# A change to a kernel

A Trainium2 kernel in raw Bass. Each change is traced through the code before it is run; then its result is given, and at the end why.

## The inputs

From the reference program:

~~~python
D_MODEL = 1024
BATCH = 1
SEQ = 512
DEPTH = 1
SB_HEADS = 8
SB_HEAD_DIM = 64
SB_WIDTH = SB_HEADS * SB_HEAD_DIM
SB_BLOCK = 128
GDN_HEADS = 4
GDN_HEAD_DIM = 128
GDN_WIDTH = GDN_HEADS * GDN_HEAD_DIM
GDN_CHUNK = 64
CONV_K = 4
EPS = 1e-6
SPLIT_SIZES = (3 * SB_WIDTH, SB_WIDTH, 3 * GDN_WIDTH, GDN_WIDTH, GDN_HEADS, GDN_HEADS, D_MODEL, D_MODEL)
N_IN = 3 * SB_WIDTH + SB_WIDTH + 3 * GDN_WIDTH + GDN_WIDTH + 2 * GDN_HEADS + 2 * D_MODEL
DIFF_HEADS = 4
DIFF_HEAD_DIM = 64
DIFF_WIDTH = DIFF_HEADS * 2 * DIFF_HEAD_DIM
FOX_HEADS = 8
FOX_HEAD_DIM = 64
FOX_WIDTH = FOX_HEADS * FOX_HEAD_DIM
MIX_WIDTH = DIFF_WIDTH + FOX_WIDTH
IN_COLS = 3 * DIFF_WIDTH + 3 * FOX_WIDTH + FOX_HEADS
D_FF = 4 * D_MODEL
N_BUCKETS = 32
MAX_DISTANCE = 128
Q_BLOCK = 128
NEG = -1e30
_drawn_inputs = setup_inputs
def setup_inputs(seed=0):
    out = dict(first_inputs(seed))
    for name, value in second_inputs(seed + 1).items():
        if name != "x":
            out[name + "_2"] = value
    return out
def setup_inputs(seed=0):
    import zlib
    import numpy as np
    out = dict(_drawn_inputs(seed))
    spreads = {}
    factors = {'b_f_2': 39.216, 'lam_q1_2': 26.158, 'lam_k1_2': 2.782, 'lam_q2_2': 8.0, 'lam_k2_2': 8.0}
    for name, (base, spread) in spreads.items():
        noise = np.random.default_rng([zlib.crc32(name.encode()), seed]).standard_normal(out[name].shape)
        drawn = base * np.exp(spread * noise) if base else spread * noise
        out[name] = __import__('jax').numpy.asarray(drawn.astype(out[name].dtype))
    for name, factor in factors.items():
        out[name] = (out[name] * factor).astype(out[name].dtype)
    return out
~~~

## The kernel

This version passes the check below. Parts that the changes do not touch are left out, as marked.

~~~python
import numpy as np
import concourse.bass as bass
from concourse import mybir
F32 = mybir.dt.float32
F32R = mybir.dt.float32r
BF16 = mybir.dt.bfloat16
ALU = mybir.AluOpType
ACT = mybir.ActivationFunctionType
AXX = mybir.AxisListType.X
P = 128
T, D = 512, 1024
NT, KT = T // P, D // P
KB = 1024
# ... lines 14 to 22 left out
def tile_bank(r, tile):
    return FIRST_BANKS[r][tile] if tile < 4 else tile % 2
SLABS_A = 0
SLABS_MERGE = 32
SLABS_BRANCH = 48
SLABS_OUT = 56
SLABS_B = 64
SLABS_OUT2 = 88
SLABS_UP = 96
# ... lines 32 to 38 stand in the diff
def bucket(dist, n_buckets=32, max_distance=128):
    exact = n_buckets // 2
    d = np.maximum(dist, 1).astype(np.float32)
# ... lines 42 to 62 left out
class Memory:
    def __init__(self, nc):
# ... lines 65 to 67 left out
        def at(name, address, shape, dt=F32):
            return nc.alloc_sbuf_tensor_at(name, shape, dt, offset=address, align_bytes=4).ap()
        self.hT = at("hT", cursor, [P, 2, KT, T], F32R)
# ... lines 71 to 86 left out
        r4 = cursor + (self.ring_at - cursor) % 512
# ... lines 88 to 113 left out
        self.banks = [nc.alloc_psum_tensor(f"bank{b}", [P, T], F32).ap() for b in range(8)]
        self.stage = at("stage", r4, [P, P])
        self.lam_v = [at(f"lam{n}", r4 + 1024 + 256 * n, [P, 64]) for n in range(4)]
        self.scr = at("norm_scratch", r4 + 2 * KB, [P, NT, D])
# ... lines 118 to 141 left out
        raw_a = off[0]
# ... lines 143 to 149 left out
        sums = off[0] + 7 * 2 * KB
        self.sbuf = [take(f"s{n}", [P, T]) for n in range(10)]
        self.stick_wT = (at("stick_wT0", sums, [P, 8, P]), at("stick_wT1", r4, [P, 32, P]))
        self.raw_tiles = [self.cin[:, n, 3:3 + T] for n in range(3)] + [self.rawsb[:, n, :] for n in range(4)] + [self.rawg]
        self.sig_gd = at("sig_gd", raw_a, [P, 8, T])
# ... lines 155 to 161 stand in the diff
        off[0] += 8 * KB
        self.rawb = take("rawb", [P, 6, T])
        self.cum = take("cum", [P, 4, T])
# ... lines 165 to 171 left out
        self.fox_v = at("fox_v", self.consts_at + 6 * 512, [P, T])
        self.qk_b = [take(f"qk{n}", [P, 2, T], F32R) for n in range(4)]
        self.bbuf = [take(f"b{n}", [P, T]) for n in range(8)]
# ... lines 175 to 179 left out
        self.scr4 = at("norm_scratch4", base + 12 * KB, [P, NT, D])
    def slab_k8(self, s):
        return self.ring[:, s].rearrange("p two (k n) -> p two k n", k=8)
    def slab_k2(self, s):
        return self.ring[:, s].rearrange("p two (k n) -> p two k n", k=2)
STICK_UNITS = ((0, 1), (2,), (3,))
# ... lines 186 to 191 stand in the diff
    return 4 * (t_ % 2) if h == 0 else 16 * (t_ % 2) + 4 * i
def stick_parts(u):
    at = 0
    for t_ in STICK_UNITS[u]:
        yield t_, at, at + (t_ + 1) * P
        at += (t_ + 1) * P
class Signals:
    def __init__(self, nc):
        one = nc.alloc_semaphore
        def four(name):
            return [one(f"{name}{n}") for n in range(4)]
        def two(name):
            return [one(f"{name}{n}") for n in range(2)]
        self.filled, self.slab_hi, self.slab_lo, self.slab_done = four("filled"), four("slab_hi"), four("slab_lo"), four("slab_done")
        self.x_in, self.rows_in, self.wab_in, self.mats_in, self.small_in = four("x_in"), one("rows_in"), one("wab_in"), one("mats_in"), one("small_in")
        self.skew_out, self.skew_in, self.x_again, self.post_in, self.forget_in = (
            one("skew_out"), one("skew_in"), one("x_again"), one("post_in"), one("forget_in"))
        self.memsets, self.cols_T, self.cols = one("memsets"), one("cols_T"), one("cols")
        self.n_sq, self.n_rstd, self.n_scaled = one("n_sq"), one("n_rstd"), one("n_scaled")
        self.n_T, self.hT_hi, self.hT_lo = one("n_T"), one("hT_hi"), one("hT_lo")
        self.small_dve, self.small_act, self.small_pe = one("small_dve"), one("small_act"), one("small_pe")
        self.w_zero = one("w_zero")
        self.tile_a = two("tile_a")
        self.delta_ps = one("delta_ps")
        self.decay_in, self.decay_exp, self.decay_diff = one("decay_in"), one("decay_exp"), one("decay_diff")
        self.g_out = one("g_out")
        self.conv = one("conv")
        self.q_sig, self.k_sig, self.v_sig, self.g_sig, self.sbg_sig = one("q_sig"), one("k_sig"), one("v_sig"), one("g_sig"), one("sbg_sig")
        self.q_dve, self.k_dve, self.v_dve, self.g_dve, self.sbg_dve = one("q_dve"), one("k_dve"), one("v_dve"), one("g_dve"), one("sbg_dve")
        self.q_sq, self.k_norm, self.k_gate = one("q_sq"), one("k_norm"), one("k_gate")
        self.gram_set, self.bk_kd, self.qg = one("gram_set"), one("bk_kd"), one("qg")
        self.diag, self.steps = one("diag"), one("steps")
        self.inv, self.lev_c, self.lev_ps, self.lev_y, self.lev_zero = one("inv"), one("lev_c"), one("lev_ps"), one("lev_y"), one("lev_zero")
        self.state_ps, self.state, self.w_set = one("state_ps"), one("state"), one("w_set")
        self.o_sum, self.o_dve, self.o_act, self.ogd_lo = one("o_sum"), one("o_dve"), one("o_act"), one("ogd_lo")
        self.sb_qk, self.sb_T, self.sb_v = one("sb_qk"), one("sb_T"), one("sb_v")
        self.sb_z, self.sb_wT, self.sb_av = two("sb_z"), two("sb_wT"), two("sb_av")
        self.sb_act, self.sb_w, self.sb_l, self.sb_x = two("sb_act"), two("sb_w"), two("sb_l"), two("sb_x")
        self.osb_dve, self.osb_hi = one("osb_dve"), one("osb_hi")
        self.mg_sig, self.mg_min = one("mg_sig"), one("mg_min")
        self.branch, self.br_hi = one("branch"), one("br_hi")
# ... lines 233 to 242 stand in the diff
        self.out = one("out_stored")
def v4(x):
    return x.rearrange("p (c f) -> p c f", c=4)
# ... lines 246 to 249 left out
def chunk(x, c):
    return x[:, c * P:(c + 1) * P]
def by_level(x, l):
    return x.rearrange("p (cb two w) -> p cb two w", two=2, w=1 << l)
def sync_program(nc, t, out, m, s):
    sp = nc.sync
    w1, w2 = t["w_in"], t["w_in_2"]
    def rows_of_x(j):
        sp.dma_start(m.x1[:, j, :], t["x"][0, j * P:(j + 1) * P, :]).then_inc(s.x_in[j], 16)
    def begin(n):
        if n >= 4:
            sp.wait_ge(s.slab_lo[n % 4], n // 4)
# ... lines 262 to 265 left out
    def tall(n, low, high, c0, high_k0):
        begin(n)
        sp.dma_start(raw_k8(n)[:, 0:4, :], columns(low, c0, 0)).then_inc(s.filled[n % 4], 16)
        sp.dma_start(raw_k8(n)[:, 4:8, :], columns(high, c0, high_k0)).then_inc(s.filled[n % 4], 16)
    def wide(n, w, k0, c0):
        begin(n)
        rows = w[0].rearrange("(k p) n -> p k n", p=P)
        slot = m.raw_ring[:, n % 4, :].rearrange("p (k n) -> p k n", k=2)
        for j in range(2):
            sp.dma_start(slot[:, j, :], rows[:, k0 + j, c0:c0 + 512]).then_inc(s.filled[n % 4], 16)
# ... lines 276 to 311 left out
    for n in range(8):
# ... lines 313 to 318 left out
        if n == 5:
            for q in range(4):
                sp.wait_ge(s.slab_done[q], (SLABS_BRANCH + 4 + q) // 4 + 1)
# ... lines 322 to 327 left out
    def sums_for(i):
        if i == 0:
            sp.wait_ge(s.cum_out, 16)
        if i > 1:
            sp.wait_ge(s.f_dve[0], 16 * (i - 2) + 13)
# ... lines 333 to 344 stand in the diff
            sums_for(2)
    for n in range(8):
        half, kk = divmod(n, 4)
        wide(SLABS_OUT2 + n, t["w_out_2"], 2 * kk if half else OUT2_K[kk], half * 512)
# ... lines 349 to 360 left out
    sp.wait_ge(s.out, 16 * 2 * NT)
def tensor_program(nc, m, s):
    pe = nc.tensor
    banks, mat = m.banks, m.mat
    ident = mat["ident"]
    class Tall:
        def __init__(self, slab, tiles, bank_free, done=0):
            self.slab, self.tiles, self.bank_free, self.at = slab, tiles, bank_free, 24 * done
        def to(self, end):
            while self.at < end:
                tile, term = divmod(self.at, 24)
                k, part = divmod(term, 3)
                n, bank = self.slab + tile, banks[tile % 2]
                if term == 0:
                    pe.wait_ge(s.slab_lo[n % 4], n // 4 + 1)
                    self.bank_free(tile)
                a, b = PARTS[part]
                p = pe.matmul(bank, m.slab_k8(n % 4)[:, a, k, :], m.hT[:, b, k, :], start=term == 0, stop=term == 23)
                if term == 23:
                    p.then_inc(s.slab_done[n % 4], 1)
                self.at += 1
        def rest(self):
            self.to(24 * self.tiles)
    def norm_transposes(scr, r, half):
        pe.wait_ge(s.n_scaled, 4 * r + 2 * half + 2)
        if half:
            pe.wait_ge(s.hT_lo, 16 * r + 8)
        for k in range(KT):
            o = banks[NORM_BANKS[r][half][k // 2]][:, HALF * (k % 2):HALF * (k % 2) + HALF]
            for j in range(2):
                p = pe.transpose(chunk(o, j), scr[:, 2 * half + j, k * P:(k + 1) * P], ident)
            if k % 2:
                p.then_inc(s.n_T, 1)
    def half_first(r, slab):
        f = slice(HALF, 2 * HALF)
        n, bank = slab, banks[tile_bank(r, 0)]
        for k in range(KT):
            pe.wait_ge(s.hT_hi, 16 * r + 8 + k + 1)
            for a in range(2):
                pe.matmul(bank[:, f], m.slab_k8(n % 4)[:, a, k, :], m.hT[:, 0, k, f], start=k == 0 and a == 0, stop=False)
        for k in range(KT):
            pe.wait_ge(s.hT_lo, 16 * r + 8 + k + 1)
            p = pe.matmul(bank[:, f], m.slab_k8(n % 4)[:, 0, k, :], m.hT[:, 1, k, f], start=False, stop=k == KT - 1)
        p.then_inc(s.slab_done[n % 4], 1)
    def half_tiles(r, slab, half, tiles=(0, 1, 2, 3)):
        f = slice(HALF * half, HALF * half + HALF)
        for tile in tiles:
            n, bank = slab + tile, banks[tile_bank(r, tile)]
            if half == 0:
                pe.wait_ge(s.slab_lo[n % 4], n // 4 + 1)
            for k in range(KT):
                if tile == 0:
                    pe.wait_ge(s.hT_lo, 16 * r + 8 * half + max(k + 1, 2))
                for part, (a, b) in enumerate(PARTS):
# ... lines 415 to 420 stand in the diff
                p = pe.matmul(acc[0:64, :], w[:, k, :], m.hT[:, b, k, :], start=k == 0 and b == 0, stop=k == KT - 1 and b == 1)
        return p
    def narrow_rows(sums, acc):
        for j in range(NT):
# ... lines 425 to 428 left out
    for _ in range(14):
        pe.matmul(banks[3], zeros[:, 0:P], zeros, start=True, stop=True)
    pe.wait_ge(s.rows_in, 16 * 6)
    pe.transpose(banks[2][:, 0:73], m.stage[0:73, :], ident[0:73, 0:73]).then_inc(s.cols_T, 1)
# ... lines 433 to 438 left out
    def tile_a_free(first):
        def wait(tile):
            if (first + tile) // 2:
                pe.wait_ge(s.tile_a[tile % 2], (first + tile) // 2)
        return wait
    tiles = Tall(SLABS_A, 8, tile_a_free(0), 4)
# ... lines 445 to 465 left out
    def delta_gate_rows():
        pe.wait_ge(s.cols, 2)
        pe.transpose(banks[4][0:16, 0:P], m.gcum.rearrange("p h c -> p (h c)"), ident).then_inc(s.cols_T, 1)
# ... lines 469 to 537 left out
        pe.matmul(chunk(banks[7], c), S, chunk(qg, c), start=True, stop=False)
# ... lines 539 to 549 left out
    qc, kc, vn, La, Lb, pa, pb, _, _, sgate = m.sbuf
# ... lines 551 to 559 left out
    def stick_z(i, u):
        for h in range(2):
            hp = slice(64 * h, 64 * h + 64)
# ... lines 563 to 577 left out
    def stick_av(i, pair):
# ... lines 579 to 583 left out
        for j in range(3, 2 - top, -1):
            for h in range(2):
                hp, v0 = slice(64 * h, 64 * h + 64), j * P + 64 * h
                low, high = stick_place(i, h, top - 1) + j - 4 + top, stick_place(i, h, top) + j - 3 + top
                if j > 3 - top:
                    o, weights = banks[4][hp, (top - 1) * P:(top + 1) * P], m.stick_wT[h][:, low:high + 1:high - low, :]
                else:
                    o, weights = banks[4][hp, top * P:(top + 1) * P], m.stick_wT[h][:, high, :]
# ... lines 592 to 596 left out
        tiles = Tall(SLABS_A + 8 * (i + 1), 8, tile_a_free(8 * (i + 1)))
# ... lines 598 to 662 left out
    tiles = Tall(SLABS_MERGE, 16, merge_free)
# ... lines 664 to 718 left out
    for c in range(8):
        n = SLABS_BRANCH + c
        ba, bb = banks[2 - 2 * (c % 2)], banks[3 - 2 * (c % 2)]
        pe.wait_ge(s.slab_lo[n % 4], n // 4 + 1)
# ... lines 723 to 726 left out
        for bank, src, k0 in ((ba, m.osb, 0), (bb, m.ogd, 4)):
# ... lines 728 to 730 left out
        p.then_inc(s.slab_done[n % 4], 1)
    def half_slab(n, src, kk, half_banks, rows, first, last, order=(0, 1, 2, 3), ready=lambda j: None):
# ... lines 733 to 740 left out
    def half_by_tokens(slab, src, half_banks, scr, r):
        for pair in range(2):
            for q in range(4):
                n = slab + q
                w = m.slab_k2(n % 4)
                if pair == 0:
                    pe.wait_ge(s.slab_lo[n % 4], n // 4 + 1)
# ... lines 748 to 756 left out
                if pair == 1:
                    p.then_inc(s.slab_done[n % 4], 1)
    def next_halves(slab, scr, r):
        half_tiles(r, slab, 0)
        norm_transposes(scr, r, 1)
        half_first(r, slab)
        half_tiles(r, slab, 1, (1, 2, 3))
    for q in range(4):
        n = SLABS_OUT + q
        pe.wait_ge(s.slab_lo[n % 4], n // 4 + 1)
        pe.wait_ge(s.branch, 4 * (8 if q == 3 else 6))
        for p in half_slab(n, m.merged, 2 * q, (4, 5, 6, 7), (0, 1), q == 0, q == 3):
# ... lines 769 to 788 stand in the diff
        if j < 3:
            pe.matmul(banks[7][0:8, (j + 1) * P:T].rearrange("p (c f) -> p c f", f=P), m.fl[:, j, :],
                      mat["ones"].unsqueeze(1).broadcast_to([P, 3 - j, P]), start=False, stop=False, skip_group_check=True)
# ... lines 792 to 825 stand in the diff
                p = pe.matmul(banks[pair[n][part]][:, 0:w], qd[hp, a, t_ * P:w], kd2[hp, b, 0:w], start=k == 0, stop=k == 2)
                if k == 2:
                    p.then_inc(s.d_ps[n], 1)
    def diff_z(i, n, r, part, pair):
        t_ = DIFF_T[n][r]
# ... lines 831 to 839 stand in the diff
            p = pe.matmul(banks[pair[n][part]][:, 0:w], qd[hp, a, t_ * P:w], kd2[hp, b, 0:w], start=k == 0, stop=k == 2)
        p.then_inc(s.d_ps[n], 1)
    def diff_rows_T(i, n, r, pair):
        t_ = DIFF_T[n][r]
        pe.wait_ge(s.d_w[n], 10 * i + 5 * r + 5)
        for c in range(t_ + 1):
            p = pe.transpose(chunk(banks[pair[n][0]], c), chunk(diff_rows[2 * n], c), ident)
        p.then_inc(s.d_ps[n], 1)
    def diff_av(i, n, r, pair):
# ... lines 849 to 855 stand in the diff
        for c in range(4):
            p = pe.transpose(chunk(banks[bank], c), chunk(od, c), ident)
        p.then_inc(s.d_mT, 1)
# ... lines 859 to 866 stand in the diff
        for k, (a, b) in enumerate(PARTS):
            for h in range(2):
                hp = slice(64 * h, 64 * h + 64)
                pe.matmul(banks[6 + h][:, 0:w], qf[hp, a, t_ * P:w], kf[hp, b, 0:w], start=k == 0, stop=k == 2)
        for h in range(2):
            pe.matmul(banks[6 + h][:, t_ * P:w], m.ident_b, m.causal_b, start=False, stop=True, skip_group_check=True).then_inc(s.f_ps[h], 1)
    def fox_rows_T(i, h, t_):
        pe.wait_ge(s.f_dve[h], 16 * i + 4 * t_ + 4)
        for c in range(t_ + 1):
            p = pe.transpose(chunk(banks[6 + h], t_ - c if h else c), chunk(fox_rows[h], c), ident)
        p.then_inc(s.f_ps[h], 1)
# ... lines 878 to 938 stand in the diff
    class HeadsOut:
        def __init__(self):
            self.at = 0
            pe.wait_ge(s.d_mix, 3)
            pe.wait_ge(s.f_mix, 3)
            self.steps = self.every()
        def copied(self, j):
            if j < 2:
                pe.wait_ge(s.tile_b[j], 12)
        def every(self):
            for q in range(4):
                n = SLABS_OUT2 + q
                pe.wait_ge(s.slab_lo[n % 4], n // 4 + 1)
                for p in half_slab(n, m.mix, OUT2_K[q], (0, 1, 2, 3), (0, 1) if q < 2 else (0,), q == 0, False, (2, 3, 0, 1), self.copied):
                    yield p
                if q < 2:
                    p.then_inc(s.slab_done[n % 4], 1)
        def to(self, end):
            while self.at < end:
                next(self.steps)
# ... lines 959 to 967 stand in the diff
    tiles.to(11)
    diff_z(i, 1, 0, 0, last_pairs)
    diff_z(i, 0, 0, 1, last_pairs)
    tiles.to(14)
    diff_z(i, 1, 0, 1, last_pairs)
# ... lines 973 to 1014 left out
    pe.wait_ge(s.f_mix, 4)
    for q in (2, 3):
# ... lines 1017 to 1019 left out
        p.then_inc(s.slab_done[n % 4], 1)
    half_by_tokens(SLABS_OUT2 + 4, m.mix, (4, 5, 6, 7), m.scr3, 2)
    next_halves(SLABS_UP, m.scr3, 2)
    for c in range(4, 32):
        n = SLABS_UP + c
        pe.wait_ge(s.slab_lo[n % 4], n // 4 + 1)
# ... lines 1026 to 1029 left out
        p.then_inc(s.slab_done[n % 4], 1)
    for half in range(2):
# ... lines 1032 to 1035 left out
        for c in range(16 - 4 * half):
# ... lines 1037 to 1040 left out
            pe.wait_ge(s.slab_lo[n % 4], n // 4 + 1)
# ... lines 1042 to 1046 left out
            p.then_inc(s.slab_done[n % 4], 1)
    for j, slabs in ((0, (0, 1)), (1, (0, 1)), (0, (2, 3)), (1, (2, 3)), (2, (0, 1, 2, 3)), (3, (0, 1, 2, 3))):
        for q in slabs:
# ... lines 1050 to 1052 left out
            if j == 0:
                pe.wait_ge(s.u_lo[q], 8)
                pe.wait_ge(s.slab_lo[n % 4], n // 4 + 1)
# ... lines 1056 to 1060 left out
def scalar_program(nc, t, m, s):
    act = nc.scalar
    banks = m.banks
    def split(n):
        q = n % 4
        act.wait_ge(s.filled[q], 32 * (n // 4 + 1))
        if n >= 4:
            act.wait_ge(s.slab_done[q], n // 4)
        act.copy(m.ring[:, q, 0, :], m.raw_ring[:, q, :]).then_inc(s.slab_hi[q], 1)
    def norm_squares(r, j, src, scr, col):
        act.activation(scr[:, j, :], src[:, j, :], ACT.Square, accum_out=m.stat[:, col + j:col + j + 1]).then_inc(s.n_sq, 1)
# ... lines 1072 to 1114 left out
    def tile_a(g, early=False):
        n, b = g % 8, g % 2
        slab = SLABS_A + g
# ... lines 1118 to 1158 left out
    def delta_k_norm(i):
        ks = m.k_stat
# ... lines 1161 to 1211 left out
    def delta_out(i, slab=None):
# ... lines 1213 to 1218 left out
        act.activation(tmp, banks[5], ACT.Ln, bias=m.eps_q, scale=1.0 / P).then_inc(s.o_act, 1)
# ... lines 1220 to 1224 left out
    qc, kc, vn, La, Lb, pa, pb, _, _, sgate = m.sbuf
# ... lines 1226 to 1298 left out
    def merge_tile(n):
        slab = SLABS_MERGE + n
# ... lines 1301 to 1303 left out
        act.wait_ge(s.slab_done[slab % 4], slab // 4 + 1)
        if n == 4:
            act.wait_ge(s.steps, 120)
# ... lines 1307 to 1352 left out
    for c in range(8):
        split(SLABS_BRANCH + c + 2)
        act.wait_ge(s.branch, 4 * c + 3)
        act.copy(m.merged[:, 0, c, :], m.mtmp[:, c % 2, 0, :]).then_inc(s.br_hi, 1)
    def row_squares(r, j, half, bank, scr):
        f = slice(512 * half, 512 * half + 512)
        act.activation(scr[:, j, f], banks[bank], ACT.Square, accum_out=m.stat[:, 8 + 3 * j + half:9 + 3 * j + half]).then_inc(s.r_sq[half], 1)
    def norm_scale(r, j, scr):
        act.wait_ge(s.n_rstd, 2 * (4 * r + j + 1))
        act.activation(scr[:, j, :], m.x1[:, j, :], ACT.Copy, scale=m.stat[:, 4 + j:5 + j]).then_inc(s.n_scaled, 1)
    def residual(r, slab, lo_banks, hi_banks, scr, split_next, weight):
        act.wait_ge(s.slab_done[(slab - 1) % 4], (slab - 1) // 4 + 1)
# ... lines 1365 to 1381 left out
        act.wait_ge(s.slab_done[(slab + 3) % 4], (slab + 3) // 4 + 1)
        row_squares(r, 3, 1, hi_banks[3], scr)
        split(split_next + 3)
        for j in range(2, NT):
            act.wait_ge(s.row_added, 8 * r + 2 * j + 2)
            norm_squares(r + 1, j, m.x1, scr, 4)
        norm_high(r + 1, 1, weight)
    for n in range(SLABS_OUT + 2, SLABS_OUT + 8):
        split(n)
# ... lines 1391 to 1428 stand in the diff
            act.wait_ge(s.d_mT, i)
# ... lines 1430 to 1447 stand in the diff
        st = m.stat[:, 8 * n + 2 * part:8 * n + 2 * part + 2]
        act.wait_ge(s.d_max[n], 8 * i + 4 * r + 2 * part + 2)
        act.activation(sc, sc, ACT.Exp, bias=st[:, 0:1], accum_out=st[:, 1:2]).then_inc(s.d_act[n], 1)
    def diff_p(i, n, r, bank):
        w = (DIFF_T[n][r] + 1) * P
        act.wait_ge(s.d_ps[n], 8 * i + 4 * r + 3)
        act.copy(diff_rows[2 * n][:, 0:w], banks[bank][:, 0:w]).then_inc(s.d_act[n], 1)
    def diff_square(i, n, r):
        t_ = DIFF_T[n][r]
        act.wait_ge(s.d_o[n], 2 * i + r + 1)
        act.activation(diff_rows[2 * n][:, 0:P], chunk(od, t_), ACT.Square, accum_out=m.stat[:, 24 + t_:25 + t_]).then_inc(s.d_act[n], 1)
    def diff_mix(i, bank):
        act.wait_ge(s.d_mT, i + 1)
        act.copy(m.mix[:, 0, i, :], banks[bank]).then_inc(s.d_mhi, 1)
# ... lines 1462 to 1466 left out
    def fox_p(i, h, t_):
        w = (t_ + 1) * P
        act.wait_ge(s.f_ps[h], 9 * i + 2 * t_ + 2)
        dst = m.fox_wT[:, 3 - t_, 4 - t_:5, :] if h else m.fox_wT[:, t_, 0:t_ + 1, :]
        act.copy(dst.rearrange("p c f -> p (c f)"), banks[6 + h][:, 0:w]).then_inc(s.f_act[h], 1)
    def fox_mix(i):
# ... lines 1473 to 1527 stand in the diff
    diff_exp(i, 0, 0, 0)
    diff_exp(i, 0, 0, 1)
# ... lines 1530 to 1563 left out
    act.wait_ge(s.f_mix, 4)
# ... lines 1565 to 1567 left out
    def split_u(c):
        q = c % 4
        if c >= 4:
            n = SLABS_DOWN + c - 4
            act.wait_ge(s.slab_done[n % 4], n // 4 + 1)
        k0 = 2 * (c % 16)
        act.copy(m.ring_u[:, q, 0, :], m.u[:, k0:k0 + 2, :].rearrange("p a b -> p (a b)")).then_inc(s.u_hi[q], 1)
    for c in range(32):
# ... lines 1576 to 1578 left out
        act.wait_ge(s.slab_done[n % 4], n // 4 + 1)
        act.activation(m.u[:, c, :], banks[tile_bank(2, c)], ACT.Relu).then_inc(s.relu[c % 2], 1)
# ... lines 1581 to 1596 left out
    for j in range(NT):
# ... lines 1598 to 1602 left out
        act.activation(st[:, 1:2], st[:, 1:2], ACT.Ln, scale=1.0 / D, bias=st[:, 2:3]).then_inc(s.r_rstd, 1)
        act.wait_ge(s.r_rstd, 2 * (8 + j) + 1)
        act.activation(st[:, 2:3], st[:, 1:2], ACT.Exp, scale=-0.5).then_inc(s.r_rstd, 1)
def vector_program(nc, t, m, s):
    dve = nc.vector
    banks, mat = m.banks, m.mat
    ident = mat["ident"]
    stat = m.stat
    def norm_scale(r, j, src, scr, col):
        dve.wait_ge(s.n_rstd, 2 * (4 * r + j + 1))
        dve.tensor_scalar(scr[:, j, :], src[:, j, :], stat[:, col + j:col + j + 1], None, ALU.mult).then_inc(s.n_scaled, 1)
    def norm_low(r, half, weight):
        f = slice(HALF * half, HALF * half + HALF)
        for k in range(KT):
            src = banks[NORM_BANKS[r][half][k // 2]][:, HALF * (k % 2):HALF * (k % 2) + HALF]
            dve.wait_ge(s.hT_hi, 16 * r + 8 * half + 2 * (k // 2) + 2)
            dve.scalar_tensor_tensor(m.hT[:, 1, k, f], src, weight[:, k:k + 1], m.hT[:, 0, k, f].bitcast(F32),
                                     ALU.mult, ALU.subtract).then_inc(s.hT_lo, 1)
# ... lines 1621 to 1637 left out
        at = 12 * i + 4 * n
# ... lines 1639 to 1659 left out
    dve.tensor_copy(m.ahead_b, mat["ahead"]).then_inc(s.small_dve, 1)
# ... lines 1661 to 1668 left out
    dve.tensor_scalar(m.late, mat["after"], NEG, None, ALU.mult)
# ... lines 1670 to 1689 left out
    dve.tensor_scalar(m.front, mat["after"], NEG, -NEG, ALU.mult, ALU.add)
# ... lines 1691 to 1712 left out
    def delta_keys(i):
        ks = m.k_stat
# ... lines 1715 to 1801 left out
    qc, kc, vn, La, Lb, pa, pb, _, _, sgate = m.sbuf
# ... lines 1803 to 1811 left out
        at = 3 * i + u
# ... lines 1813 to 1922 left out
    for c in range(8):
# ... lines 1924 to 1926 left out
        dve.wait_ge(s.slab_done[n % 4], n // 4 + 1)
# ... lines 1928 to 1940 left out
    def row_weight(r, j, half, bank, weight):
        dve.wait_ge(s.r_sq[half], 4 * r + j + 1)
        dve.tensor_tensor(banks[bank], banks[bank], weight[:, 512 * half:512 * half + 512], ALU.mult).then_inc(s.row_scaled, 1)
    def row_add(r, j, lo_bank, hi_bank):
# ... lines 1945 to 1947 left out
        for half, bank in enumerate((lo_bank, hi_bank)):
            f = slice(512 * half, 512 * half + 512)
            dve.scalar_tensor_tensor(m.x1[:, j, f], banks[bank], st[:, 2:3], m.x1[:, j, f], ALU.mult, ALU.add).then_inc(s.row_added, 1)
# ... lines 1951 to 1979 left out
    dve.wait_ge(s.small_act, 14)
    dve.scalar_tensor_tensor(m.fl, fz, 0.0, fe, ALU.min, ALU.subtract).then_inc(s.small_dve, 1)
# ... lines 1982 to 1989 stand in the diff
            dve.wait_ge(done, 4 * i + 2 * (n % 3) + 1)
            dve.scalar_tensor_tensor(dst[:, 1, :], m.rawb[:, n, :], scale, dst[:, 0, :].bitcast(F32), ALU.mult, ALU.subtract).then_inc(done, 1)
    def diff_max(i, n, r, part, bank):
        w = (DIFF_T[n][r] + 1) * P
        mx = stat[:, 8 * n + 2 * part:8 * n + 2 * part + 1]
        at = 8 * i + 4 * r + 2 * part
# ... lines 1996 to 2007 left out
        at = 10 * i + 5 * r
# ... lines 2009 to 2019 left out
    def diff_o(i, n, r, bank):
        dve.wait_ge(s.d_ps[n], 8 * i + 4 * r + 4)
        dve.tensor_copy(chunk(od, DIFF_T[n][r]), banks[bank][:, 0:P]).then_inc(s.d_o[n], 1)
    def diff_norm(i):
        dve.wait_ge(s.d_rstd, 2 * (i + 1))
        for t_ in range(NT):
            dve.scalar_tensor_tensor(chunk(od, t_), chunk(od, t_), stat[:, 24 + t_:25 + t_], m.sg_bc, ALU.mult, ALU.mult).then_inc(s.d_n, 1)
    def diff_mix(i, bank):
        dve.wait_ge(s.d_mhi, i + 1)
        dve.tensor_tensor(m.mix[:, 1, i, :], banks[bank], m.mix[:, 0, i, :].bitcast(F32), ALU.subtract).then_inc(s.d_mix, 1)
# ... lines 2030 to 2032 left out
        at = 16 * i + 4 * t_
# ... lines 2034 to 2048 left out
    def fox_mix(i):
        dve.wait_ge(s.f_mhi, i + 1)
        dve.tensor_tensor(m.mix[:, 1, 4 + i, :], banks[6], m.mix[:, 0, 4 + i, :].bitcast(F32), ALU.subtract).then_inc(s.f_mix, 1)
# ... lines 2052 to 2162 left out
def gpsimd_program(nc, m, s):
    pool = nc.gpsimd
    mat, stat = m.mat, m.stat
    def split(n):
        q = n % 4
        pool.wait_ge(s.slab_hi[q], n // 4 + 1)
        pool.tensor_tensor(m.ring[:, q, 1, :], m.raw_ring[:, q, :], m.ring[:, q, 0, :].bitcast(F32), ALU.subtract).then_inc(s.slab_lo[q], 1)
    def rstd(dst, n, ready, value, done, before):
        w = dst.shape[1]
        pool.wait_ge(ready, value)
# ... lines 2173 to 2242 left out
    delta_level(i, 5)
    split(n + 4)
    delta_level(i, 6)
# ... lines 2246 to 2260 stand in the diff
    split(SLABS_OUT2 + 6)
    split(SLABS_OUT2 + 7)
    residual(1, SLABS_UP)
    for n in range(SLABS_UP + 4, SLABS_END):
        split(n)
    for j in range(NT):
        st = stat[:, 8 + 3 * j:11 + 3 * j]
        pool.wait_ge(s.r_sq[0], 8 + j + 1)
        pool.tensor_scalar(st[:, 2:3], st[:, 0:1], 1.0 / D, EPS, ALU.mult, ALU.add).then_inc(s.row_sum, 1)
# ... lines 2270 to 2297 left out
~~~

## The check

Each version is built for the chip and then run in the instruction-level simulator with its race detector on. The run must end, and the outputs must be finite and agree with the reference within bounds. A version can fail by a data race, a semaphore race, a deadlock, NaN or inf, wrong values, a read of memory that it has not written, or a refusal by the build. The simulator fills memory that was never written with NaN and refuses most reads of bytes that still belong to an earlier tile. The race detector takes semaphore waits and drains, with what follows from them, as order. Queue order serves between TensorE's matmuls and transposes, except in the row-tile case below; on another engine it does not order a compute instruction's write after an earlier compute instruction's read, whatever the distance. It also counts as data races, when nothing orders them, two engines on one PSUM bank and 32-partition quadrant, reads included; two matmuls from different row tiles of one tiling mode into one bank and quadrant; and two Pool instructions in which different Q7 cores both read or both write the same 16 partitions, the cores being counted from each operand's start partition. A wait on an engine's compute instruction covers its earlier compute instructions. Most reads of SBUF or PSUM bytes last written under another tensor's name are refused, padding included.

## Change 1, to the kernel above

~~~diff
--- before.py
+++ after.py
@@ -32,7 +32,9 @@
 SLABS_DOWN = 128
 SLABS_END = 160
 A_COLS = [2048, 2560, 3072, 0, 512, 1024, 1536, 3584]
-B_COLS = [0, 512, 1024, 1536, 2048, 2560]
+B_COLS = [0, 512, 1536, 2048]
+B_RAW = [0, 1, 3, 4]
+VALUES, FORGET_VALUES = 0, 8
 MERGE0 = 4104
 OUT2_K = (0, 4, 2, 6)
 PARTS = ((0, 0), (0, 1), (1, 0))
@@ -155,7 +157,8 @@
         self.merged = at("merged", raw_a + 16 * KB + 512, [P, 2, 8, T], F32R)
         self.mtmp = at("mtmp", raw_a + 48 * KB + 512, [P, 2, 2, T])
         self.post1 = at("post1", r4, [P, D])
-        self.scr2 = at("norm_scratch2", r4 + 12 * KB, [P, NT, D])
+        self.scr2 = at("norm_scratch2", raw_a + 48 * KB + 512, [P, NT, D])
+        self.v_rows = at("v_rows", r4 + 16 * KB, [P, 8, T])
         self.bias_w = at("bias_w", r4 + 32 * KB, [P, 4, T])
         off[0] = r4
         self.mix = take("mix", [P, 2, 8, T], F32R)
@@ -186,6 +189,8 @@
 STICK_COLS = (3 * P, 3 * P, 4 * P)
 def delta_done(i):
     return 5 + 4 * (i - 1) if i else 0
+def first_tile(i):
+    return 8 + 4 * i if i else 4
 def stick_place(i, h, t_):
     if t_ == 1:
         return stick_place(i, h, 0) + 1
@@ -233,10 +238,10 @@
         self.half_done, self.r_sq, self.r_rstd = one("half_done"), two("r_sq"), one("r_rstd")
         self.row_sum, self.row_scaled, self.row_added = one("row_sum"), one("row_scaled"), one("row_added")
         self.tile_b = two("tile_b")
-        self.d_qk, self.d_T, self.d_v = one("d_qk"), one("d_vT"), one("d_v")
+        self.d_qk, self.v_ps = one("d_qk"), one("v_ps")
         self.d_ps, self.d_act, self.d_max, self.d_w, self.d_o = two("d_ps"), two("d_act"), two("d_max"), two("d_w"), two("d_o")
         self.d_rstd, self.d_n, self.d_mT, self.d_mhi, self.d_mix = one("d_rstd"), one("d_n"), one("d_mT"), one("d_mhi"), one("d_mix")
-        self.f_qk, self.f_vT, self.f_v = one("f_qk"), one("f_vT"), one("f_v")
+        self.f_qk = one("f_qk")
         self.cum_out, self.f_c, self.f_ps, self.f_dve, self.f_act = one("cum_out"), two("f_c"), two("f_ps"), two("f_dve"), two("f_act")
         self.f_mhi, self.f_mix = one("f_mhi"), one("f_mix")
         self.relu, self.u_sq, self.u_hi, self.u_lo = two("relu"), one("u_sq"), four("u_hi"), four("u_lo")
@@ -333,12 +338,15 @@
             sp.wait_ge(s.f_dve[1], 16 * (i - 2) + 13)
         sp.dma_start(m.cum[:, 2 * (i % 2):2 * (i % 2) + 2, :], m.cums[2 * i:2 * i + 2, :].partition_broadcast(P)).then_inc(s.f_c[i % 2], 16)
     for n in range(24):
-        i, c = divmod(n, 6)
-        tall(SLABS_B + n, w2, w2, B_COLS[c] + i * P, 4)
-        if n == 10:
+        if n // 4 in (VALUES // 4, FORGET_VALUES // 4):
+            wide(SLABS_B + n, w2, 2 * (n % 4), 1024 if n < 4 else 2560)
+        else:
+            i = 0 if n < 8 else n // 4 - 2
+            tall(SLABS_B + n, w2, w2, B_COLS[n % 4] + i * P, 4)
+        if n == 12:
             sp.wait_ge(s.small_dve, 29)
             sp.dma_start(m.cums, m.cumT).then_inc(s.cum_out, 16)
-        if n == 11:
+        if n == 13:
             sums_for(0)
             sums_for(1)
         if n == 20:
@@ -415,6 +423,38 @@
                     p = pe.matmul(bank[:, f], m.slab_k8(n % 4)[:, a, k, :], m.hT[:, b, k, f], start=k == 0 and part == 0, stop=k == 7 and part == 2)
             if half == 1:
                 p.then_inc(s.slab_done[n % 4], 1)
+    def value_products(bank, slab, j, ks, parts, first, last, ready=lambda k: None, release=False):
+        for k in ks:
+            n = slab + k // 2
+            pe.wait_ge(s.slab_lo[n % 4], n // 4 + 1)
+            ready(k)
+            for a, b in parts:
+                p = pe.matmul(bank, m.hT[:, b, k, j * P:(j + 1) * P], m.slab_k2(n % 4)[:, a, k % 2, :],
+                              start=first and k == 0 and (a, b) == parts[0], stop=last and k == KT - 1 and (a, b) == parts[-1])
+                yield p
+            if release and k % 2:
+                p.then_inc(s.slab_done[n % 4], 1)
+    def first_values(slab, scr):
+        def low(at):
+            def wait(k):
+                pe.wait_ge(s.hT_lo, at + max(k + 1, 2))
+            return wait
+        def high(k):
+            pe.wait_ge(s.hT_hi, 24 + k + 1)
+        bank = [banks[tile_bank(1, j)] for j in range(4)]
+        for _ in value_products(bank[0], slab, 0, range(KT), PARTS, True, True, low(16)):
+            pass
+        for p in value_products(bank[1], slab, 1, range(KT), PARTS, True, True):
+            pass
+        p.then_inc(s.v_ps, 2)
+        norm_transposes(scr, 1, 1)
+        for _ in value_products(bank[2], slab, 2, range(KT), ((0, 0), (1, 0)), True, False, high):
+            pass
+        for p in value_products(bank[2], slab, 2, range(KT), ((0, 1),), False, True, low(24)):
+            pass
+        p.then_inc(s.v_ps, 1)
+        for _ in value_products(bank[3], slab, 3, range(KT), PARTS, True, True, release=True):
+            pass
     def narrow(w, acc):
         for k in range(KT):
             for b in range(2):
@@ -769,20 +809,41 @@
             pass
         p.then_inc(s.slab_done[n % 4], 1)
     half_by_tokens(SLABS_OUT + 4, m.merged, (0, 1, 2, 3), m.scr2, 1)
-    next_halves(SLABS_B, m.scr2, 1)
+    first_values(SLABS_B, m.scr2)
     def tile_b_free(first):
         def wait(tile):
-            if (first + tile) // 2:
-                pe.wait_ge(s.tile_b[tile % 2], (first + tile) // 2)
+            pe.wait_ge(s.tile_b[tile % 2], (first + tile) // 2)
         return wait
-    tiles = Tall(SLABS_B, 6, tile_b_free(0), 4)
-    tiles.to(98)
+    class ValuesAhead:
+        def __init__(self):
+            self.at, self.tall = 0, Tall(SLABS_B + 12, 4, tile_b_free(12))
+            self.steps = self.every()
+        def every(self):
+            free = tile_b_free(FORGET_VALUES)
+            for j in range(NT):
+                free(j)
+                for p in value_products(banks[j % 2], SLABS_B + FORGET_VALUES, j, range(KT), PARTS, True, True, release=j == NT - 1):
+                    yield p
+                if j < NT - 1:
+                    p.then_inc(s.v_ps, 1)
+        def to(self, end):
+            while self.at < min(end, 24 * NT):
+                next(self.steps)
+                self.at += 1
+            if end >= 24 * NT:
+                for _ in self.steps:
+                    pass
+                self.tall.to(end - 24 * NT)
+        def rest(self):
+            self.to(48 * NT)
+    tiles = Tall(SLABS_B + 4, 4, tile_b_free(4))
+    tiles.to(16)
     pe.wait_ge(s.small_dve, 24)
     narrow(m.wf_s, banks[2]).then_inc(s.small_pe, 1)
-    tiles.to(111)
+    tiles.to(32)
     pe.wait_ge(s.small_dve, 26)
     narrow_rows(m.f_sums, banks[6]).then_inc(s.small_pe, 1)
-    tiles.to(138)
+    tiles.to(60)
     pe.wait_ge(s.small_dve, 28)
     for j in range(NT):
         p = pe.matmul(banks[7][0:8, j * P:(j + 1) * P], m.fl[:, j, :], mat["upper"], start=j == 0, stop=j == 3, skip_group_check=True)
@@ -792,34 +853,24 @@
     p.then_inc(s.small_pe, 1)
     tiles.rest()
     qd, kd2, qf, kf = m.qk_b
-    vd, od, *diff_rows = m.bbuf[:6]
-    vf, fox_rows = m.fox_v, m.bbuf[6:]
+    od, diff_rows = m.bbuf[1], m.bbuf[2:6]
+    fox_rows = m.bbuf[6:]
     DIFF_T = ((3, 0), (2, 1))
     pairs = ((2, 3), (4, 5))
     last_pairs = ((4, 4), (5, 5))
-    def diff_v_rows(i, pair):
+    def diff_bank_free(i):
         if i:
             pe.wait_ge(s.d_mix, i)
         else:
             pe.wait_ge(s.small_dve, 29)
-        pe.wait_ge(s.tile_b[0], 3 * i + 2)
-        for c in range(4):
-            p = pe.transpose(chunk(banks[pair[0][0]], c), m.rawb[:, 2, c * P:(c + 1) * P], ident)
-        p.then_inc(s.d_T, 1)
-    def fox_v_rows(i):
-        if i:
-            pe.wait_ge(s.f_mix, i)
-        pe.wait_ge(s.tile_b[1], 3 * i + 3)
-        for c in range(4):
-            p = pe.transpose(chunk(banks[6], c), m.rawb[:, 5, c * P:(c + 1) * P], ident)
-        p.then_inc(s.f_vT, 1)
     def diff_z_pair(i, n, r, pair):
         t_ = DIFF_T[n][r]
         w = (t_ + 1) * P
         pe.wait_ge(s.d_qk, 4 * i + 4)
-        pe.wait_ge(s.d_v, i + 1)
         if r:
             pe.wait_ge(s.d_o[n], 2 * i + 1)
+        else:
+            diff_bank_free(i)
         for k, (a, b) in enumerate(PARTS):
             for part in range(2):
                 hp = slice(64 * part, 64 * part + 64)
@@ -831,9 +882,10 @@
         w, hp = (t_ + 1) * P, slice(64 * part, 64 * part + 64)
         if part == 0:
             pe.wait_ge(s.d_qk, 4 * i + 4)
-            pe.wait_ge(s.d_v, i + 1)
             if r:
                 pe.wait_ge(s.d_o[n], 2 * i + 1)
+            else:
+                diff_bank_free(i)
         if pair[n][0] == pair[n][1] and part:
             pe.wait_ge(s.d_max[n], 8 * i + 4 * r + 1)
         for k, (a, b) in enumerate(PARTS):
@@ -849,7 +901,7 @@
         t_ = DIFF_T[n][r]
         pe.wait_ge(s.d_act[n], 8 * i + 4 * r + 3)
         for c in range(t_ + 1):
-            p = pe.matmul(banks[pair[n][1]][:, 0:P], chunk(diff_rows[2 * n], c), chunk(vd, c), start=c == 0, stop=c == t_)
+            p = pe.matmul(banks[pair[n][1]][:, 0:P], chunk(diff_rows[2 * n], c), chunk(m.v_rows[:, i, :], c), start=c == 0, stop=c == t_)
         p.then_inc(s.d_ps[n], 1)
     def diff_mix(i, bank):
         pe.wait_ge(s.d_n, 4 * (i + 1))
@@ -859,8 +911,8 @@
     def fox_z(i, t_):
         w = (t_ + 1) * P
         pe.wait_ge(s.f_qk, 4 * i + 4)
-        if t_ == 0:
-            pe.wait_ge(s.f_v, i + 1)
+        if t_ == 0 and i:
+            pe.wait_ge(s.f_mix, i)
         if 4 * i + t_:
             pe.wait_ge(s.f_act[0], 8 * i + 2 * t_)
             pe.wait_ge(s.f_act[1], 8 * i + 2 * t_)
@@ -878,61 +930,62 @@
     def fox_av(i):
         pe.wait_ge(s.f_act[0], 8 * (i + 1))
         pe.wait_ge(s.f_act[1], 8 * (i + 1))
+        if i == 0:
+            tile_b_free(FORGET_VALUES + NT)(0)
+            tile_b_free(FORGET_VALUES + NT)(1)
         for c in range(4):
             o = banks[6][:, c * P:T].rearrange("p (t f) -> p t f", f=P)
             for h in range(2):
                 hp, v0 = slice(64 * h, 64 * h + 64), c * P + 64 * h
                 weights = m.fox_wT[:, 0:4 - c, 4 - c, :][:, ::-1] if h else m.fox_wT[:, c:4, c, :]
-                p = pe.matmul(o[hp], vf[:, v0:v0 + 64], weights, start=c == 0, stop=c == 3, skip_group_check=True)
+                p = pe.matmul(o[hp], m.v_rows[:, 4 + i, v0:v0 + 64], weights, start=c == 0, stop=c == 3, skip_group_check=True)
                 if c == 3:
                     p.then_inc(s.f_ps[h], 1)
     for i in range(3):
-        tiles = Tall(SLABS_B + 6 * (i + 1), 6, tile_b_free(6 * (i + 1)))
-        tiles.to(1)
-        diff_v_rows(i, pairs)
-        tiles.to(16)
-        fox_v_rows(i)
-        tiles.to(19)
+        tiles = Tall(SLABS_B + first_tile(i + 1), 4, tile_b_free(first_tile(i + 1))) if i else ValuesAhead()
+        def upto(place):
+            tiles.to(place * 2 // 3 if i else place * 4 // 3)
+        upto(19)
         diff_z_pair(i, 1, 0, pairs)
         diff_z_pair(i, 0, 0, pairs)
         fox_z(i, 0)
-        tiles.to(31)
+        upto(31)
         fox_rows_T(i, 0, 0)
-        tiles.to(34)
+        upto(34)
         fox_rows_T(i, 1, 0)
-        tiles.to(51)
+        upto(51)
         diff_rows_T(i, 1, 0, pairs)
-        tiles.to(54)
+        upto(54)
         diff_rows_T(i, 0, 0, pairs)
         fox_z(i, 1)
-        tiles.to(58)
+        upto(58)
         diff_av(i, 1, 0, pairs)
-        tiles.to(63)
+        upto(63)
         diff_av(i, 0, 0, pairs)
         fox_rows_T(i, 1, 1)
         fox_rows_T(i, 0, 1)
-        tiles.to(64)
-        tiles.to(69)
+        upto(64)
+        upto(69)
         diff_z_pair(i, 1, 1, pairs)
         diff_z_pair(i, 0, 1, pairs)
         fox_z(i, 2)
-        tiles.to(86)
+        upto(86)
         fox_rows_T(i, 0, 2)
-        tiles.to(91)
+        upto(91)
         fox_rows_T(i, 1, 2)
-        tiles.to(97)
-        tiles.to(102)
+        upto(97)
+        upto(102)
         fox_z(i, 3)
-        tiles.to(109)
+        upto(109)
         diff_rows_T(i, 1, 1, pairs)
         diff_rows_T(i, 0, 1, pairs)
-        tiles.to(116)
+        upto(116)
         diff_av(i, 0, 1, pairs)
         fox_rows_T(i, 1, 3)
         diff_av(i, 1, 1, pairs)
-        tiles.to(122)
+        upto(122)
         fox_rows_T(i, 0, 3)
-        tiles.to(128)
+        upto(128)
         fox_av(i)
         diff_mix(i, 4)
         tiles.rest()
@@ -959,9 +1012,6 @@
                 self.at += 1
     i = 3
     tiles = HeadsOut()
-    tiles.to(1)
-    diff_v_rows(i, last_pairs)
-    fox_v_rows(i)
     tiles.to(10)
     diff_z(i, 0, 0, 0, last_pairs)
     fox_z(i, 0)
@@ -1391,38 +1441,52 @@
     act.wait_ge(s.post_in, 16)
     residual(0, SLABS_OUT + 4, (4, 5, 6, 7), (0, 1, 2, 3), m.scr2, SLABS_B, m.aprew_col)
     def tile_b(g):
-        n, b, i = g % 6, g % 2, g // 6
+        n, b, i = B_RAW[g % 4], g % 2, max(g // 4 - 2, 0)
         slab = SLABS_B + g
-        if g > 1:
+        if g not in (7, 8, 9):
             split(slab + 2)
+        if g == 7:
+            for ahead in range(2, 5):
+                split(slab + ahead)
         act.wait_ge(s.slab_done[slab % 4], slab // 4 + 1)
         if i:
             if n in (0, 1):
                 act.wait_ge(s.d_qk, 4 * (i - 1) + 2 * n + 2)
-            elif n == 2:
-                act.wait_ge(s.d_T, i)
-            elif n in (3, 4):
+            else:
                 act.wait_ge(s.f_qk, 4 * (i - 1) + 2 * (n - 2))
-            else:
-                act.wait_ge(s.f_vT, i)
         act.copy(m.rawb[:, n, :], banks[tile_bank(1, g)]).then_inc(s.tile_b[b], 1)
+    def values_b(first, j):
+        h0, last = (4, SLABS_B + FORGET_VALUES) if first else (0, SLABS_B)
+        if j == 3:
+            if not first:
+                split(last + 4)
+                split(last + 5)
+            act.wait_ge(s.slab_done[3], last // 4 + 1)
+        else:
+            act.wait_ge(s.v_ps, (3 if first else 0) + j + 1)
+        bank = banks[tile_bank(1, first + j)].rearrange("p (h f) -> p h f", h=4)
+        act.copy(m.v_rows[:, h0:h0 + 4, j * P:(j + 1) * P], bank).then_inc(s.tile_b[j % 2], 1)
     act.wait_ge(s.hT_lo, 32)
     act.dma_start(m.wf.rearrange("p (k n) -> p k n", k=8), t["w_in_2"][0].rearrange("(k p) n -> p k n", p=P)[:, :, 3072:3080]).then_inc(s.forget_in, 16)
     act.dma_start(m.sg_bc, t["subln_g_2"][0].partition_broadcast(P)).then_inc(s.forget_in, 16)
+    values_b(VALUES, 0)
+    values_b(VALUES, 1)
     act.wait_ge(s.forget_in, 32)
     act.wait_ge(s.w_zero, 3)
     act.copy(m.wf_s[:, :, 0:8], m.wf.rearrange("p (k n) -> p k n", k=8)).then_inc(s.small_act, 1)
-    for g in range(4):
-        tile_b(g)
+    values_b(VALUES, 2)
+    values_b(VALUES, 3)
+    tile_b(4)
+    tile_b(5)
     fe = m.stat[:, 32:64].rearrange("p (t h) -> p t h", t=4)
     fz = m.stat[:, 0:32].rearrange("p (t h) -> p t h", t=4)
-    tile_b(4)
     act.wait_ge(s.small_dve, 27)
     log_of_sigmoid(fe, fz, s.small_act, 11)
-    tile_b(5)
+    tile_b(6)
+    tile_b(7)
     qd, kd2, qf, kf = m.qk_b
-    vd, od, *diff_rows = m.bbuf[:6]
-    vf, fox_rows = m.fox_v, m.bbuf[6:]
+    od, diff_rows = m.bbuf[1], m.bbuf[2:6]
+    fox_rows = m.bbuf[6:]
     DIFF_T = ((3, 0), (2, 1))
     def heads_high(i):
         if i:
@@ -1430,18 +1494,12 @@
             act.wait_ge(s.f_ps[0], 9 * i)
             act.wait_ge(s.f_ps[1], 9 * i)
         for n, dst, ready, value, scale, done in (
-                (0, qd, s.tile_b[0], 3 * i + 1, 64 ** -0.5, s.d_qk), (3, qf, s.tile_b[1], 3 * i + 2, 64 ** -0.5, s.f_qk),
-                (1, kd2, s.tile_b[1], 3 * i + 1, 1.0, s.d_qk), (4, kf, s.tile_b[0], 3 * i + 3, 1.0, s.f_qk)):
+                (0, qd, s.tile_b[0], first_tile(i) // 2 + 1, 64 ** -0.5, s.d_qk), (3, qf, s.tile_b[0], first_tile(i) // 2 + 2, 64 ** -0.5, s.f_qk),
+                (1, kd2, s.tile_b[1], first_tile(i) // 2 + 1, 1.0, s.d_qk), (4, kf, s.tile_b[1], first_tile(i) // 2 + 2, 1.0, s.f_qk)):
             act.wait_ge(ready, value)
             if n % 3:
                 act.wait_ge(done, 4 * i + 2)
             act.activation(dst[:, 0, :], m.rawb[:, n, :], ACT.Copy, scale=scale).then_inc(done, 1)
-    def diff_v(i, bank):
-        act.wait_ge(s.d_T, i + 1)
-        act.copy(vd, banks[bank]).then_inc(s.d_v, 1)
-    def fox_v(i):
-        act.wait_ge(s.f_vT, i + 1)
-        act.copy(vf, banks[6]).then_inc(s.f_v, 1)
     def diff_exp(i, n, r, part):
         w = (DIFF_T[n][r] + 1) * P
         sc = diff_rows[2 * n + part][:, 0:w]
@@ -1473,55 +1531,67 @@
         act.wait_ge(s.f_ps[0], 9 * (i + 1))
         act.wait_ge(s.f_ps[1], 9 * (i + 1))
         act.copy(m.mix[:, 0, 4 + i, :], banks[6]).then_inc(s.f_mhi, 1)
+    def ahead(i, tile):
+        if i == 0:
+            values_b(FORGET_VALUES, tile)
+    def copies(i, tile):
+        tile_b(first_tile(i + 1) + tile)
     for i in range(3):
-        g = 6 * (i + 1)
-        diff_v(i, 2)
         heads_high(i)
-        fox_v(i)
+        ahead(i, 0)
         fox_exp(i, 0, 0)
         fox_exp(i, 1, 0)
-        tile_b(g)
         diff_exp(i, 1, 0, 0)
         fox_p(i, 0, 0)
         diff_exp(i, 0, 0, 0)
+        ahead(i, 1)
         diff_exp(i, 1, 0, 1)
         diff_exp(i, 0, 0, 1)
         fox_p(i, 1, 0)
+        if i:
+            copies(i, 0)
+        ahead(i, 2)
         diff_p(i, 0, 0, 2)
         diff_p(i, 1, 0, 4)
         fox_exp(i, 0, 1)
         fox_exp(i, 1, 1)
-        tile_b(g + 1)
+        if i == 0:
+            split(SLABS_B + FORGET_VALUES + 4)
         diff_square(i, 1, 0)
         fox_p(i, 1, 1)
         diff_square(i, 0, 0)
         fox_p(i, 0, 1)
-        tile_b(g + 2)
+        if i == 0:
+            split(SLABS_B + FORGET_VALUES + 5)
         fox_exp(i, 1, 2)
         fox_exp(i, 0, 2)
         diff_exp(i, 1, 1, 0)
         diff_exp(i, 0, 1, 0)
         diff_exp(i, 1, 1, 1)
         diff_exp(i, 0, 1, 1)
+        if i:
+            copies(i, 1)
+        ahead(i, 3)
         fox_p(i, 1, 2)
         fox_p(i, 0, 2)
-        tile_b(g + 3)
+        if i == 0:
+            copies(i, 0)
         fox_exp(i, 1, 3)
         fox_exp(i, 0, 3)
+        copies(i, 2 if i else 1)
         diff_p(i, 0, 1, 2)
         diff_p(i, 1, 1, 4)
         diff_square(i, 0, 1)
         diff_square(i, 1, 1)
         fox_p(i, 1, 3)
         fox_p(i, 0, 3)
-        tile_b(g + 4)
+        if i == 0:
+            copies(i, 2)
         fox_mix(i)
         diff_mix(i, 4)
-        tile_b(g + 5)
+        copies(i, 3)
     i = 3
     heads_high(i)
-    diff_v(i, 4)
-    fox_v(i)
     fox_exp(i, 0, 0)
     diff_exp(i, 1, 0, 0)
     fox_exp(i, 1, 0)
@@ -1982,8 +2052,8 @@
     dve.wait_ge(s.small_pe, 6)
     dve.tensor_scalar(m.cumT, banks[7][0:8, :], -1.0, None, ALU.mult).then_inc(s.small_dve, 1)
     qd, kd2, qf, kf = m.qk_b
-    vd, od, *diff_rows = m.bbuf[:6]
-    vf, fox_rows = m.fox_v, m.bbuf[6:]
+    od, diff_rows = m.bbuf[1], m.bbuf[2:6]
+    fox_rows = m.bbuf[6:]
     DIFF_T = ((3, 0), (2, 1))
     def heads_qk(i):
         for n, dst, scale, done in ((0, qd, 64 ** -0.5, s.d_qk), (3, qf, 64 ** -0.5, s.f_qk), (1, kd2, 1.0, s.d_qk), (4, kf, 1.0, s.f_qk)):
@@ -2246,15 +2316,14 @@
     for n in range(SLABS_MERGE + 7, SLABS_OUT + 8):
         split(n)
     residual(0, SLABS_B)
-    for n in range(SLABS_B + 4, SLABS_B + 8):
+    for n in range(SLABS_B + 4, SLABS_B + 14):
         split(n)
     for i in range(3):
-        n = SLABS_B + 6 * i + 8
-        for q in range(4):
+        n = SLABS_B + 4 * i + 14
+        for q in range(3):
             split(n + q)
         diff_rstd(i)
-        split(n + 4)
-        split(n + 5)
+        split(n + 3)
     for n in range(SLABS_OUT2 + 2, SLABS_OUT2 + 6):
         split(n)
     diff_rstd(3)
~~~

### Trace

1. Hunks in order.
- Columns: `B_COLS` loses the value columns, and `B_RAW` is new; `VALUES`, `FORGET_VALUES` are 0, 8.
- Memory: `scr2` moves to `raw_a + 48 KB + 512`; `v_rows` [P,8,T] sits at `r4 + 16 KB`.
- `first_tile`; signals `d_T, d_v, f_vT, f_v` go, `v_ps` comes.
- Sync: slabs 0-3 and 8-11 use `wide`; cumsum DMAs move to n=12, 13.
- PE: `value_products`, `first_values`, `ValuesAhead`, `diff_bank_free`, new waits and `upto`.
- ACT: `tile_b` renumbered, `values_b`, `ahead`, `copies`.
- DVE: names only. Pool: split order around `diff_rstd`.

2. `v_rows` against `mix`. `mix` is 32 KB at r4, so `mix[:, 1, h]` starts at r4+16 KB+2h KB, exactly where `v_rows[:, h]` starts. Does the low write destroy values still needed? For head i, `diff_av(i)` precedes PE `diff_mix`, which raises `d_mT`; ACT raises `d_mhi` after it, and DVE writes `mix[:, 1, i]` after `wait_ge(s.d_mhi, i + 1)`. The fox side runs `f_ps` 9(i+1), `f_mhi`, then `mix[:, 1, 4 + i]`. Each head's values die before being overwritten, and the high half ends at r4+16 KB.

3. `scr2` against `mtmp`, which shares its first 8 KB. ACT's residual starts after `slab_done` of slab 59, for which PE waited `branch` >= 32. That covers the copies out of `mtmp`. `merged` ends at raw_a+48.5 KB, where `scr2` begins. The upper 8 KB has earlier owners in omitted lines; nothing printed reads them at this time. The last read is `norm_transposes(scr, 1, 1)`, and ACT's value copies follow `hT_lo` >= 32, hence those transposes.

4. Value layout. `wide` loads rows 2(n%4)+j, columns 1024..1535 (or 2560..3071). The product has stationary `m.hT[:, b, k, j*P:(j+1)*P]` and a moving [128,512], so the output is token rows by 4 heads × 128, one bank. `values_b` writes head h, columns jP..: chunk c of `v_rows[:, h]` holds tokens cP.., the same form the transposes gave. `PARTS` keeps a for weights and b for activations.

5. `first_values`. Tokens 0-255 need `hT_lo` 16+max(k+1,2), up to 24; tile 2 takes `hT_hi` 24+k+1, then `hT_lo` 24+. Could norm transposes hit a value bank still in use? The replaced code held finished first halves in all four `FIRST_BANKS[1]` banks across the same transposes, so these sets must be disjoint. `v_ps` goes 2, then 3; ACT waits 1, 2, 3, and tile 3 waits `slab_done[3]` >= 17, slab 67's own count.

6. ACT splits. Split 68 needs slab 64 done, released in tile 3; `values_b(VALUES, 3)` issues splits 68, 69 before its copy. `tile_b` 4, 5, 6 split 70, 71, 72; `tile_b(7)` splits 73, 74, 75, the last waiting on slab 71, which PE can finish because bank 1 needs only `tile_b[1]` >= 3 (tile 5). Then 76, 77 stand alone, and tiles 12..23 give 78..89. No slab is missed or doubled.

7. Pool: 68..77, then 78, 79, 80, rstd, 81; then 82, 83, 84, rstd, 85; then 86, 87, 88, rstd, 89. Does rstd(0) wait behind something that waits on it? Split 80 comes from `tile_b(14)`, before ACT's `fox_mix` and `diff_mix`, so the high part exists. In i=1 split 84 comes in `tile_b(18)`, earlier still; split 85, needed after rstd, comes after `diff_mix`.

8. `tile_b` counts. `tile_b[0]` copies: values 0, 2 → 2; tiles 4, 6 → 4; forget 0, 2 → 6; 12, 14 → 8; 16, 18 → 10; 20, 22 → 12. `heads_high(0)` waits 3 and 4, `heads_high(1)` 7 and 8: correct owners, the same for `tile_b[1]`. `HeadsOut.copied` waits 12, which both `tile_b` semaphores reach. Reuse of `rawb` for i=1 waits `d_qk` 2 and 4, `f_qk` 2 and 4, covering ACT and DVE readers.

9. Loop i=0 by hand. `upto(19)` is 25 steps: forget tile 0 ends at 24, giving `v_ps` 4. Tile 1 ends at 48 within `upto(51)` = 68, after both fox transposes; ACT needs it only after `diff_exp(0,0,0)`. Tile 2 ends at 72 = `upto(54)`, and its increment belongs to matmul 72 though attached later. Is that late attachment harmful? It alters the instruction object, just as `HeadsOut` attaches its own.
Split 76 needs step 78, in `upto(63)` = 84, following `diff_av(1,0)`, whose `diff_p` ACT has already issued. Split 77 needs step 84. Forget tile 3 ends at 96 in `upto(86)` = 114, after the `diff_z_pair` calls ACT consumed. Tile 13 starts in `upto(91)` = 121 and waits `tile_b[1]` >= 6, forget tile 3, copied before `fox_p(1,2)`. Tile 13 ends at 144, within `upto(109)` = 145, ahead of the transposes for `diff_p(0,1)`. Tile 14 ends at 168, within 170, before `fox_av`. No cycle.

10. Loop i=1: `upto(51)` = 34 finishes tile 16 (24), `upto(86)` = 57 finishes 17 (48), `upto(109)` = 72 finishes 18. ACT's copies sit after the same points. Tile 18 waits `tile_b[0]` >= 9, tile 16; tile 19 waits `tile_b[1]` >= 9, tile 17. i=2 repeats this with four more.

11. Sync. At n=12 it stalls on `small_dve` 29 with slabs up to 12 requested; PE needs only slabs 4-6 for that. n=13 needs slab 73's low split, whose high split is already in `tile_b(7)`, so sums 0 and 1 arrive before ACT needs slab 76. n=20 follows split 80.

12. Removed waits. `d_v` had ordered bank 2 against ACT; `diff_bank_free` now waits `d_mix` i, or `small_dve` 29 for i=0, which follows DVE's reads of the small banks. `fox_z(i,0)` waits `f_mix` i; at i=0 the preceding `diff_z_pair` already took 29 on the same engine. The Trainium skill raises PSUM collisions per bank × quadrant, reads included; `d_mix` follows all ACT and DVE reads of banks 2-5 through `diff_norm`.

13. First reads of values. `diff_av(0)` follows Tall's `tile_b[0]`, `tile_b[1]` >= 2. `fox_av(0)` has both banks' `tile_b` >= 6, all four forget copies. Later heads inherit these. Both operands stay F32, as with `vd` and `vf`.

14. No fault appears. The riskiest new access is `v_rows` lying under low `mix`, closed by `dve.wait_ge(s.d_mhi, i + 1)` and `dve.wait_ge(s.f_mhi, i + 1)`. Residual doubt rests on omitted owners of the bytes under `scr2`. The forecast is that the version passes.

Verdict before the run: it passes the check (chance of passing: 83 in 100).

### Result

The version passed the check. It also gave the right result on a Trainium2 chip.

## Why change 1 passed

A near version deadlocked:

~~~text
DeadlockException: Deadlock detected!
simulate(): machine quiescent with 29 timeline(s) still parked — deadlock:
  core 0 I-10042: parked on SemWait { wait: SyncWait { sync_type: semaphore, id: 217, ant_name: Some("d_act1"), wait_mode: sem_ge_imm, wait_value: Some(4), wait_reg: None }, receive_overhead_ns: 7 }
  core 0 I-11094: parked on SemWait { wait: SyncWait { sync_type: semaphore, id: 106, ant_name: Some("slab_hi2"), wait_mode: sem_ge_imm, wait_value: Some(20), wait_reg: None }, receive_overhead_ns: 35 }
[cut]
~~~

From that version to this one (the hunks that bear on the fault; 2 others are left out):

~~~diff
--- before.py
+++ after.py
@@ -1531,16 +1532,12 @@
         act.wait_ge(s.f_ps[1], 9 * (i + 1))
         act.copy(m.mix[:, 0, 4 + i, :], banks[6]).then_inc(s.f_mhi, 1)
-    def copies(i, place):
-        g = first_tile(i + 1)
+    def ahead(i, tile):
         if i == 0:
-            if place in (0, 1, 2, 3):
-                values_b(FORGET_VALUES, place)
-            elif place < 8:
-                tile_b(g + place - 4)
-        elif place in (1, 3, 5, 7):
-            tile_b(g + place // 2)
+            values_b(FORGET_VALUES, tile)
+    def copies(i, tile):
+        tile_b(first_tile(i + 1) + tile)
     for i in range(3):
         heads_high(i)
-        copies(i, 0)
+        ahead(i, 0)
         fox_exp(i, 0, 0)
         fox_exp(i, 1, 0)
@@ -1548,18 +1545,23 @@
         fox_p(i, 0, 0)
         diff_exp(i, 0, 0, 0)
-        copies(i, 1)
+        ahead(i, 1)
         diff_exp(i, 1, 0, 1)
         diff_exp(i, 0, 0, 1)
         fox_p(i, 1, 0)
-        copies(i, 2)
+        if i:
+            copies(i, 0)
+        ahead(i, 2)
         diff_p(i, 0, 0, 2)
         diff_p(i, 1, 0, 4)
         fox_exp(i, 0, 1)
         fox_exp(i, 1, 1)
-        copies(i, 3)
+        if i == 0:
+            split(SLABS_B + FORGET_VALUES + 4)
         diff_square(i, 1, 0)
         fox_p(i, 1, 1)
         diff_square(i, 0, 0)
         fox_p(i, 0, 1)
+        if i == 0:
+            split(SLABS_B + FORGET_VALUES + 5)
         fox_exp(i, 1, 2)
         fox_exp(i, 0, 2)
@@ -1568,10 +1570,14 @@
         diff_exp(i, 1, 1, 1)
         diff_exp(i, 0, 1, 1)
-        copies(i, 4)
+        if i:
+            copies(i, 1)
+        ahead(i, 3)
         fox_p(i, 1, 2)
         fox_p(i, 0, 2)
-        copies(i, 5)
+        if i == 0:
+            copies(i, 0)
         fox_exp(i, 1, 3)
         fox_exp(i, 0, 3)
+        copies(i, 2 if i else 1)
         diff_p(i, 0, 1, 2)
         diff_p(i, 1, 1, 4)
~~~

The easiest place to break is where ACT takes the fourth forget-value tile. `values_b(FORGET_VALUES, 3)` waits `slab_done[3]` >= 19, the release of slab 75 at PE step 96. PE stands at 92 after `upto(69)`, then must issue `diff_z_pair` and `fox_z(i, 2)` before `upto(86)` = 114. `fox_z(0, 2)` waits for 4 on both `f_act` semaphores, so ACT must already have issued `fox_p(i, 1, 1)` and `fox_p(i, 0, 1)`.

This version puts `ahead(i, 3)` after those copies and after `diff_exp(i, 0, 1, 1)`, so PE can reach step 96. The near version called `copies(i, 3)`, which for i = 0 is that same tile, before `diff_square(i, 1, 0)` and both `fox_p(.., 1)`. ACT then waited for step 96 and PE could not get past `fox_z(0, 2)`.

The message fits. `d_act1` >= 4 needs the increment of `diff_square(0, 1, 0)`, which stands right behind the stuck wait; the parked instruction is likely DVE's. `slab_hi2` >= 20 is Pool's low split of slab 78, whose high split comes from `tile_b(12)`, placed later at `copies(i, 4)`. The rule, that a queue stops at an unmet wait, comes from the code and the message.

The trace in hindsight. The forecast was right. Step 9 decided it: forget tile 3 ends at 96 inside `upto(86)` = 114, and ACT's copy stands after the work PE needs first. It names the `diff_z_pair` calls but leaves out the tighter link, `fox_z(0, 2)` waiting for `f_act` 4.

Step 11's "sums 0 and 1 arrive before ACT needs slab 76" is not shown by its argument: slabs 76 and 77 are requested at n=12 and n=13, before either `sums_for`.

Steps 3 and 5 rested partly on left-out lines, the owners under `scr2` and the contents of `FIRST_BANKS`. The pass settles both for the simulator; the chip run gave the right result.

To carry over. When one engine's copies of another engine's tiles are interleaved with a second pipeline, find the producer's step that releases each tile and list every wait the producer meets before it. Check that the copying engine issues what those waits need ahead of its own wait.
